# A change to a kernel

A Trainium2 kernel in Tile. Each change is traced through the code before it is run; then its result is given, and at the end why.

## The inputs

From the reference program:

~~~python
D_MODEL = 2048
BATCH = 1
SEQ = 512
DEPTH = 1
CHUNK = 64
EPS = 1e-6
MIX_WIDTH = D_MODEL
SSD_HEAD_DIM = 64
SSD_INNER = MIX_WIDTH // 2
SSD_HEADS = SSD_INNER // SSD_HEAD_DIM
SSD_GROUPS = 2
SSD_STATE = 128
SSD_CONV = 4
SSD_CONV_DIM = SSD_INNER + 2 * SSD_GROUPS * SSD_STATE
FOX_HEAD_DIM = 64
FOX_INNER = MIX_WIDTH - SSD_INNER
FOX_HEADS = FOX_INNER // FOX_HEAD_DIM
Q_BLOCK = 128
PEER_HEADS = 8
PEER_N_KEYS = 128
PEER_N_EXPERTS = PEER_N_KEYS * PEER_N_KEYS
PEER_KEY_DIM = 256
PEER_TOPK = 16
PEER_TOKEN_BLOCK = 128
IN_SPLITS = (SSD_INNER, SSD_CONV_DIM, SSD_HEADS, FOX_INNER, FOX_INNER, FOX_INNER, FOX_HEADS)
IN_PROJ_DIM = sum(IN_SPLITS)
kernel_name = "hymba_ssd_fox_peer_block"
_drawn_inputs = setup_inputs
def setup_inputs(seed: int = 0) -> dict:
    key = jax.random.key(seed)
    ks = jax.random.split(key, 20)
    f32 = jnp.float32
    nrm = lambda k, shape: jax.random.normal(k, shape, f32)
    dt0 = jnp.exp(jax.random.uniform(ks[5], (SSD_HEADS,), f32, np.log(1e-3), np.log(1e-1)))
    return {
        "x": nrm(ks[0], (BATCH, SEQ, D_MODEL)),
        "ln1_w": 1.0 + 0.02 * nrm(ks[1], (D_MODEL,)),
        "w_in": nrm(ks[2], (D_MODEL, IN_PROJ_DIM)) * D_MODEL ** -0.5,
        "conv_w": nrm(ks[3], (SSD_CONV, SSD_CONV_DIM)) * SSD_CONV ** -0.5,
        "conv_b": 0.02 * nrm(ks[4], (SSD_CONV_DIM,)),
        "dt_bias": dt0 + jnp.log(-jnp.expm1(-dt0)),
        "a_log": jnp.log(jax.random.uniform(ks[6], (SSD_HEADS,), f32, 1.0, 16.0)),
        "d_skip": 1.0 + 0.1 * nrm(ks[7], (SSD_HEADS,)),
        "ssd_norm_w": 1.0 + 0.02 * nrm(ks[8], (SSD_INNER,)),
        "fox_f_bias": jnp.linspace(1.0, 6.0, FOX_HEADS, dtype=f32) + 0.1 * nrm(ks[9], (FOX_HEADS,)),
        "w_out": nrm(ks[10], (MIX_WIDTH, D_MODEL)) * MIX_WIDTH ** -0.5,
        "ln2_w": 1.0 + 0.02 * nrm(ks[11], (D_MODEL,)),
        "peer_wq": nrm(ks[12], (D_MODEL, PEER_HEADS * PEER_KEY_DIM)) * D_MODEL ** -0.5,
        "peer_k1": nrm(ks[13], (PEER_HEADS, PEER_N_KEYS, PEER_KEY_DIM // 2)) * (PEER_KEY_DIM // 2) ** -0.5,
        "peer_k2": nrm(ks[14], (PEER_HEADS, PEER_N_KEYS, PEER_KEY_DIM // 2)) * (PEER_KEY_DIM // 2) ** -0.5,
        "peer_u": nrm(ks[15], (PEER_N_EXPERTS, D_MODEL)) * D_MODEL ** -0.5,
        "peer_v": nrm(ks[16], (PEER_N_EXPERTS, D_MODEL)) * PEER_HEADS ** -0.5,
        "lnf_w": 1.0 + 0.02 * nrm(ks[17], (D_MODEL,)),
    }
def setup_inputs(seed=0):
    import zlib
    import numpy as np
    out = dict(_drawn_inputs(seed))
    spreads = {}
    factors = {'ssd_norm_w': 8.366, 'lnf_w': 22.492, 'ln2_w': 14.494}
    for name, (base, spread) in spreads.items():
        noise = np.random.default_rng([zlib.crc32(name.encode()), seed]).standard_normal(out[name].shape)
        drawn = base * np.exp(spread * noise) if base else spread * noise
        out[name] = __import__('jax').numpy.asarray(drawn.astype(out[name].dtype))
    for name, factor in factors.items():
        out[name] = (out[name] * factor).astype(out[name].dtype)
    return out
~~~

## The kernel

This version passes the check below. Parts that the changes do not touch are left out, as marked.

~~~python
from contextlib import ExitStack
import numpy as np
import concourse.bass as bass
import concourse.tile as tile
from concourse import mybir
from concourse.masks import make_identity
F32 = mybir.dt.float32
F32R = mybir.dt.float32r
BF16 = mybir.dt.bfloat16
U32 = mybir.dt.uint32
AF = mybir.ActivationFunctionType
OP = mybir.AluOpType
AX = mybir.AxisListType
PSUM = bass.MemoryType.PSUM
DRAM = bass.MemoryType.DRAM
P = 128
T = 512
NT = 4
D = 2048
KC = 16
EPS = 1e-6
H = 16
HD = 64
PH = 8
TOPK = 16
NE = 16384
DT = 3
DN = DT * P
GB = 4
TG = 32
NTG = DN // TG
NEG = -3.0e38
LATE = 11
G_FIRST = 0.6
G_LAST = 0.6
LAG = 1
SIDE0 = -20.0
SIDE = 1.6
CAND = [16, 8, 5, 4, 3, 2, 2, 2] + [1] * 8
COFF = [int(s) for s in np.cumsum([0] + CAND)]
NCAND = COFF[-1]
B_DTF, B_SSD, B_QK, NWT = 0, 1, 13, 29
def bcast(ap, offset, dims):
    return bass.AP(tensor=ap.tensor, offset=ap.offset + offset, ap=[[0, P]] + dims)
class K:
    def __init__(self, tc, io, out, stop=None, dbg=None):
        self.tc, self.nc, self.io, self.out = tc, tc.nc, io, out
        self.stop, self.dbg = stop, dbg or {}
    def pool(self, es, name, bufs=1, space=None, **kw):
        if space is not None:
            kw["space"] = space
        if space is not DRAM:
            kw["reuse_waits"] = "tile"
        return es.enter_context(self.tc.tile_pool(name=name, bufs=bufs, **kw))
    def wload(self, src, shape, eng):
        nc = self.nc
        br, bh, bl = self.w_bufs
        raw = self.wp.tile(shape, F32, name="w_raw", tag="w_raw", bufs=br)
        nc.sync.dma_start(raw, src)
        hi = self.wp.tile(shape, F32R, name="w_hi", tag="w_hi", bufs=bh)
        lo = self.wp.tile(shape, F32R, name="w_lo", tag="w_lo", bufs=bl)
        nc.scalar.activation(hi, raw, AF.Copy)
        sub = eng.tensor_sub(lo, raw, hi.bitcast(F32))
        if eng is nc.gpsimd:
            self.pace = sub.ins
        else:
            self.pace_v = sub.ins
        return hi, lo
    def wpieces(self, src, n, piece, engines=None):
        nk, w = piece
        for i, k0 in enumerate(range(0, n, nk)):
            eng = engines[i % len(engines)] if engines else self.nc.vector
            hi, lo = self.wload(src[:, k0:k0 + nk, :], [P, nk, w], eng)
            for k in range(nk):
                yield k0 + k, hi[:, k, :], lo[:, k, :]
    def project_t(self, src, Th, Tl, ps=None):
        nc = self.nc
        if ps is None:
            ps = self.pp.tile([P, T], F32, name="mm", tag="mm", bufs=4)
        for kc, wh, wl in self.wpieces(src, KC, (8, P)):
            nc.tensor.matmul(ps, wh, Th[:, kc, :], start=(kc == 0), stop=False)
            nc.tensor.matmul(ps, wh, Tl[:, kc, :], start=False, stop=False)
            nc.tensor.matmul(ps, wl, Th[:, kc, :], start=False, stop=(kc == KC - 1))
        return ps
    def project_n(self, src, Th, Tl):
        nc = self.nc
        ps = [self.pp.tile([P, 512], F32, name="mm", tag="mm", bufs=4) for _ in range(NT)]
        for kc, wh, wl in self.wpieces(src, KC, (2, 512)):
            for t in range(NT):
                s = slice(t * P, (t + 1) * P)
                nc.tensor.matmul(ps[t], Th[:, kc, s], wh, start=(kc == 0), stop=False)
                nc.tensor.matmul(ps[t], Th[:, kc, s], wl, start=False, stop=False)
                nc.tensor.matmul(ps[t], Tl[:, kc, s], wh, start=False, stop=(kc == KC - 1))
        return ps
    def rstd(self, pool, ss, n, w, tag):
        nc = self.nc
        v = pool.tile([P, w], F32, name="rs_v", tag=tag + "v", bufs=2)
        r = pool.tile([P, w], F32, name="rs_r", tag=tag + "r", bufs=2)
        q = pool.tile([P, w], F32, name="rs_q", tag=tag + "q", bufs=2)
        nc.vector.tensor_scalar(v, ss, 1.0 / n, EPS, op0=OP.mult, op1=OP.add)
        nc.gpsimd.tensor_tensor(r, v, self.mhalf[:, :w], op=OP.pow)
        nc.vector.tensor_mul(q, r, r)
        nc.vector.tensor_mul(q, q, v)
        nc.vector.tensor_scalar(q, q, -0.5, 1.5, op0=OP.mult, op1=OP.add)
        nc.vector.tensor_mul(r, r, q)
        return r
    def to_T(self, src, t, Th, Tl, k0=0, n=KC):
        nc = self.nc
        for b in range(0, n, 4):
            tp = self.pp.tile([P, 4, P], F32, name="tp", tag="tp", bufs=2)
            for j in range(4):
                nc.tensor.transpose(tp[:, j, :], src[:, (b + j) * P:(b + j + 1) * P], self.ident)
            hs = Th[:, k0 + b:k0 + b + 4, t * P:(t + 1) * P]
            nc.scalar.activation(hs, tp, AF.Copy)
            nc.vector.tensor_sub(Tl[:, k0 + b:k0 + b + 4, t * P:(t + 1) * P], tp, hs.bitcast(F32))
    def lnrow(self, w):
        r = self.bp.tile([P, D], F32, name="lnrow", tag="lnrow", bufs=1)
        self.nc.sync.dma_start(r, bcast(w, 0, [[1, D]]))
        return r
    def new_T(self):
        return (self.tpool.tile([P, KC, T], F32R, name="T_hi", tag="T_hi", bufs=1),
                self.tpool.tile([P, KC, T], F32R, name="T_lo", tag="T_lo", bufs=1))
    def build(self):
        tc, nc = self.tc, self.nc
        with ExitStack() as es:
# ... lines 126 to 129 left out
            with ExitStack() as es_mid:
                with ExitStack() as es2:
# ... lines 132 to 134 left out
                    with ExitStack() as es3:
                        self.bp = self.pool(es3, "big")
                        self.front()
                        if self.stop == "front":
                            return
                        self.mid_split()
                    self.mid_out(es_mid)
                self.t2 = self.pool(es, "t2")
                self.sx = self.pool(es, "sx")
                self.mid_norm()
            self.wp = self.pool(es, "wpool2")
# ... lines 146 to 152 left out
    def dump(self, name, tile_ap):
        if name in self.dbg:
            self.nc.sync.dma_start(self.dbg[name], tile_ap)
    def consts(self):
        nc, io, cp = self.nc, self.io, self.cp
        self.ident = cp.tile([P, P], F32, name="ident")
        make_identity(nc, self.ident)
        self.identb = cp.tile([P, P], BF16, name="identb")
        nc.vector.tensor_copy(self.identb, self.ident)
        self.maskb = cp.tile([P, P], BF16, name="maskb")
# ... lines 163 to 165 left out
        self.maskT = cp.tile([P, P], F32, name="maskT")
# ... lines 167 to 169 left out
        self.iota = cp.tile([P, P], F32, name="iota")
        nc.gpsimd.iota(self.iota, pattern=[[1, P]], base=0, channel_multiplier=0,
                       allow_small_or_imprecise_dtypes=True)
        self.mhalf = cp.tile([P, 4], F32, name="mhalf")
        nc.vector.memset(self.mhalf, -0.5)
        self.convw = cp.tile([P, 12, 4], F32, name="convw")
        nc.scalar.dma_start(self.convw, io["conv_w"])
        self.convb = cp.tile([P, 12], F32, name="convb")
        nc.scalar.dma_start(self.convb, io["conv_b"])
        self.bias = cp.tile([64, 1], F32, name="bias")
# ... lines 180 to 182 left out
        self.sgn = cp.tile([64, 1], F32, name="sgn")
        nc.vector.memset(self.sgn[0:32, :], 1.0)
        nc.vector.memset(self.sgn[32:64, :], -1.0)
        self.alog = cp.tile([16, 1], F32, name="alog")
        nc.scalar.dma_start(self.alog, io["a_log"])
        self.dskip = cp.tile([P, H], F32, name="dskip")
        nc.scalar.dma_start(self.dskip, bcast(io["d_skip"], 0, [[1, H]]))
    def front(self):
        tc, nc, io = self.tc, self.nc, self.io
        Th, Tl = self.new_T()
        self.mixn = self.bp.tile([P, NT, 1024], F32, name="mixn", tag="mixn")
        self.mixf = self.bp.tile([P, 8, T], F32, name="mixf", tag="mixf")
        ln1 = self.lnrow(io["ln1_w"])
        with ExitStack() as es:
            xp = self.pool(es, "xp")
            for t in range(NT):
                xt = xp.tile([P, D], F32, name="xt", tag="xt", bufs=2)
                nc.sync.dma_start(xt, io["x"][t])
                jk = xp.tile([P, D], BF16, name="jk", tag="jk", bufs=2)
                ss = xp.tile([P, 1], F32, name="ss", tag="ss", bufs=2)
                nc.scalar.activation(jk, xt, AF.Square, accum_out=ss)
                r = self.rstd(xp, ss, D, 1, "n1")
                nc.vector.scalar_tensor_tensor(xt, xt, r, ln1, op0=OP.mult, op1=OP.mult)
                self.to_T(xt, t, Th, Tl)
            self.dtf(Th, Tl, xp)
        with ExitStack() as es:
            sp = self.pool(es, "ssd")
            for g in range(2):
                self.ssd(g, Th, Tl, sp)
        self.fox_v(Th, Tl)
        with ExitStack() as es:
            fp = self.pool(es, "fox")
            for hp in range(8):
                self.fox(hp, Th, Tl, fp)
        self.dump("mixn", self.mixn)
        self.dump("mixf", self.mixf)
    def dtf(self, Th, Tl, xp):
        nc, io, cp = self.nc, self.io, self.cp
        ps = self.project_t(io["wT"][B_DTF], Th, Tl)
        N = 64
        new = lambda n: xp.tile([N, T], F32, name=n, tag=n)
        v, e, s, s2, p = new("dv"), new("de"), new("dsx"), new("ds2"), new("dp")
        nc.vector.tensor_scalar(v, ps[:N, :], self.bias, self.sgn, op0=OP.add, op1=OP.mult)
        nc.vector.scalar_tensor_tensor(e, v, -1.0, v, op0=OP.mult, op1=OP.max)
        nc.scalar.activation(e, e, AF.Exp, scale=-1.0)
        nc.vector.tensor_scalar(s, e, 2.0, None, op0=OP.add)
        nc.vector.reciprocal(s, s)
        nc.vector.tensor_mul(s, s, e)
        nc.vector.tensor_mul(s2, s, s)
        nc.vector.tensor_scalar(p, s2, 1.0 / 19, None, op0=OP.mult)
        for c in (17, 15, 13, 11, 9, 7, 5, 3):
            nc.vector.scalar_tensor_tensor(p, p, 1.0 / c, s2, op0=OP.add, op1=OP.mult)
        nc.vector.scalar_tensor_tensor(p, p, 1.0, s, op0=OP.add, op1=OP.mult)
        nc.vector.tensor_scalar(p, p, 2.0, None, op0=OP.mult)
        sp = xp.tile([N, T], F32, name="softp")
        nc.vector.scalar_tensor_tensor(sp, v, 0.0, p, op0=OP.max, op1=OP.add)
        ab = xp.tile([N, T], F32, name="ab")
        nc.vector.memset(ab, 0.0)
        A = xp.tile([16, 1], F32, name="Aneg")
        nc.scalar.activation(A, self.alog, AF.Exp)
        nc.vector.tensor_scalar(e[0:16, :], sp[0:16, :], A, -1.0, op0=OP.mult, op1=OP.mult)
        ones = xp.tile([N, T], F32, name="ones", tag="ones")
        nc.vector.memset(ones, 1.0)
        for c in range(NT):
            s_ = slice(c * P, (c + 1) * P)
            nc.vector.tensor_tensor_scan(ab[0:16, s_], ones[0:16, s_], e[0:16, s_], 0.0,
                                         op0=OP.mult, op1=OP.add)
        nc.vector.tensor_tensor_scan(ab[32:48, :], ones[32:48, :], sp[32:48, :], 0.0,
                                     op0=OP.mult, op1=OP.subtract)
        self.rows = self.dp.tile([N, T], F32, name="rows")
        nc.scalar.dma_start(self.rows, ab)
        self.nab = cp.tile([P, NT, N], F32, name="nab")
        self.nsp = cp.tile([P, NT, N], F32, name="nsp")
        for src, dst in ((ab, self.nab), (sp, self.nsp)):
            tp = self.pp.tile([P, NT, N], F32, name="tp", tag="tp", bufs=2)
            for c in range(NT):
                nc.tensor.transpose(tp[:, c, :], src[:, c * P:(c + 1) * P], self.ident[:N, :N])
            nc.vector.tensor_copy(dst, tp)
        self.eac = cp.tile([P, NT, H], F32, name="eac")
        nc.scalar.activation(self.eac, self.nab[:, :, 0:16], AF.Exp)
        self.dump("ab", ab)
        self.dump("sp", sp)
    def conv(self, blk, ps, pool, tag):
        nc = self.nc
        acc = pool.tile([P, T], F32, name="cv_" + tag, tag="cv_" + tag, bufs=2 if tag == "x" else 1)
        w = lambda k: self.convw[:, blk, k:k + 1]
        nc.vector.tensor_scalar(acc, ps, w(3), self.convb[:, blk:blk + 1], op0=OP.mult, op1=OP.add)
        for k in range(3):
            n = 3 - k
            nc.vector.scalar_tensor_tensor(acc[:, n:], ps[:, :T - n], w(k), acc[:, n:],
                                           op0=OP.mult, op1=OP.add)
        nc.scalar.activation(acc, acc, AF.Silu)
        return acc
    def ssd(self, g, Th, Tl, sp):
        nc, io = self.nc, self.io
        wT = io["wT"]
        b0 = B_SSD + 6 * g
        R = 8
        CT = self.conv(10 + g, self.project_t(wT[b0 + 1], Th, Tl), sp, "C")
        BT = self.conv(8 + g, self.project_t(wT[b0], Th, Tl), sp, "B")
        Bn = sp.tile([P, NT, P], F32, name="Bn", tag="Bn")
        tp = self.pp.tile([P, NT, P], F32, name="tp", tag="tp", bufs=2)
# ... lines 285 to 287 left out
        xs = sp.tile([P, NT, 512], F32, name="xs", tag="xs")
        for j in range(4):
            xT = self.conv(4 * g + j, self.project_t(wT[b0 + 2 + j], Th, Tl), sp, "x")
            tp = self.pp.tile([P, NT, P], F32, name="tp", tag="tp", bufs=2)
# ... lines 292 to 298 left out
        nw = sp.tile([P, 512], F32, name="nw", tag="nw")
        nc.sync.dma_start(nw, bcast(io["ssd_norm_w"], g * 512, [[1, 512]]))
        ss = sp.tile([P, NT], F32, name="sss", tag="sss")
# ... lines 302 to 304 left out
        for c in range(NT):
            arow = sp.tile([P, R, P], F32, name="arow", tag="arow", bufs=1)
# ... lines 307 to 309 left out
            cd = sp.tile([P, R], F32, name="cd", tag="cd", bufs=2)
            dc = sp.tile([P, R], F32, name="dc", tag="dc", bufs=2)
# ... lines 312 to 317 left out
            cb = self.pp.tile([P, P], F32, name="at", tag="at", bufs=2)
            cs = slice(c * P, (c + 1) * P)
            nc.tensor.matmul(cb, BT[:, cs], CT[:, cs], start=True, stop=True)
            cbm = sp.tile([P, P], F32, name="cbm", tag="cbm", bufs=2)
            nc.vector.tensor_mul(cbm, cb, self.maskT)
            M = sp.tile([P, R, P], F32, name="M", tag="M", bufs=1)
            nc.vector.tensor_mul(M, arow, cbm[:, None, :].to_broadcast([P, R, P]))
            xdt = sp.tile([P, 512], F32, name="xdt", tag="xdt", bufs=1)
            nc.vector.tensor_mul(hv(xdt), hv(xs[:, c, :]), hb(dtn))
            yd = self.pp.tile([P, 512], F32, name="at", tag="at", bufs=2)
# ... lines 328 to 330 left out
            y = sp.tile([P, 512], F32, name="y", tag="y", bufs=2)
            nc.vector.tensor_mul(hv(y), hv(xs[:, c, :]), hb(self.dskip[:, g * R:(g + 1) * R]))
            nc.vector.tensor_add(y, y, yd)
            if c:
                yo = self.pp.tile([P, 512], F32, name="at", tag="at", bufs=2)
                nc.tensor.matmul(yo, CT[:, cs], prev, start=True, stop=True)
                tmp = sp.tile([P, 512], F32, name="yt", tag="yt", bufs=1)
                nc.vector.tensor_mul(hv(tmp), hv(yo), hb(self.eac[:, c, g * R:(g + 1) * R]))
                nc.vector.tensor_add(y, y, tmp)
            if c < NT - 1:
                nc.vector.tensor_mul(hv(xdt), hv(xdt), hb(dc))
                st = self.pp.tile([P, 512], F32, name="at", tag="at", bufs=2)
                nc.tensor.matmul(st, Bn[:, c, :], xdt, start=True, stop=True)
                new = sp.tile([P, 512], F32, name="prev", tag="prev", bufs=2)
# ... lines 345 to 356 left out
    def fox_v(self, Th, Tl):
        nc = self.nc
        self.vn = self.bp.tile([P, NT, 1024], F32, name="vn", tag="vn")
        for i in range(2):
            ps = self.project_n(self.io["wN"][2 + i], Th, Tl)
            for t in range(NT):
                nc.scalar.activation(self.vn[:, t, i * 512:(i + 1) * 512], ps[t], AF.Copy)
    def fox(self, hp, Th, Tl, fp):
        nc, io = self.nc, self.io
        q = fp.tile([P, T], F32, name="fq", tag="fq", bufs=2)
        k = fp.tile([P, T], F32, name="fk", tag="fk", bufs=2)
        nc.scalar.activation(q, self.project_t(io["wT"][B_QK + 2 * hp], Th, Tl), AF.Copy, scale=HD ** -0.5)
        nc.scalar.activation(k, self.project_t(io["wT"][B_QK + 2 * hp + 1], Th, Tl), AF.Copy)
        yT = self.pp.tile([P, T], F32, name="mm", tag="mm", bufs=4)
        for hh in range(2):
            h = 2 * hp + hh
            rs = slice(hh * HD, (hh + 1) * HD)
            crow = fp.tile([P, T], F32, name="crow", tag="crow", bufs=2)
            nc.sync.dma_start(crow, bcast(self.rows, (32 + h) * T, [[1, T]]))
            pT = fp.tile([P, NT, T], F32, name="pT", tag="pT", bufs=2)
            for t in range(NT):
                qe = (t + 1) * P
                S = self.pp.tile([P, T], F32, name="at", tag="at", bufs=2)
                ts_ = slice(t * P, qe)
                nc.tensor.matmul(S[:, :qe], q[rs, ts_], k[rs, :qe], start=True, stop=False,
                                 skip_group_check=True)
                nc.tensor.matmul(S[:, ts_], self.identb, self.maskb, start=False, stop=True,
                                 skip_group_check=True)
                pr = fp.tile([P, T], F32, name="pr", tag="pr", bufs=3)
                nc.vector.scalar_tensor_tensor(pr[:, :qe], S[:, :qe], self.nab[:, t, 32 + h:33 + h],
                                               crow[:, :qe], op0=OP.add, op1=OP.subtract)
                mx = fp.tile([P, 1], F32, name="mx", tag="mx", bufs=4)
                nc.vector.tensor_reduce(mx, pr[:, :qe], axis=AX.X, op=OP.max, negate=True)
                sm = fp.tile([P, 1], F32, name="sm", tag="sm", bufs=4)
                nc.scalar.activation(pr[:, :qe], pr[:, :qe], AF.Exp, bias=mx, accum_out=sm)
                nc.vector.reciprocal(sm, sm)
                nc.vector.tensor_scalar(pr[:, :qe], pr[:, :qe], sm, None, op0=OP.mult)
                tp = self.pp.tile([P, NT, P], F32, name="tp", tag="tp", bufs=2)
                for c in range(t + 1):
                    nc.tensor.transpose(tp[:, c, :], pr[:, c * P:(c + 1) * P], self.ident)
                nc.scalar.activation(pT[:, :t + 1, ts_], tp[:, :t + 1, :], AF.Copy)
                for c in range(t + 1):
                    nc.tensor.matmul(yT[rs, ts_], self.vn[:, c, h * HD:(h + 1) * HD], pT[:, c, ts_],
                                     start=(c == 0), stop=(c == t), skip_group_check=True)
        nc.vector.tensor_copy(self.mixf[:, hp, :], yT)
    def mid_split(self):
        nc = self.nc
        self.mixT = Th, Tl = self.new_T()
        for t in range(NT):
            self.to_T(self.mixn[:, t, :], t, Th, Tl, 0, 8)
        for c in range(8):
            nc.scalar.activation(Th[:, 8 + c, :], self.mixf[:, c, :], AF.Copy)
            nc.vector.tensor_sub(Tl[:, 8 + c, :], self.mixf[:, c, :], Th[:, 8 + c, :].bitcast(F32))
    def mid_out(self, es):
        nc, io = self.nc, self.io
        mp = self.mp = self.pool(es, "mid", side="right")
        self.ln2 = mp.tile([P, D], F32, name="ln2")
        nc.sync.dma_start(self.ln2, bcast(io["ln2_w"], 0, [[1, D]]))
        self.x1d = [self.dp.tile([P, D], F32, name=f"x1d{t}") for t in range(NT)]
        self.x1 = x1 = [mp.tile([P, D], F32, name=f"x1_{t}") for t in range(NT)]
        self.ss2 = ss = [mp.tile([P, 4], F32, name=f"ss2_{t}") for t in range(NT)]
        for dc in range(4):
            cs = slice(dc * 512, (dc + 1) * 512)
            for t in range(NT):
                nc.sync.dma_start(x1[t][:, cs], io["x"][t][:, cs])
            ps = self.project_n(io["wo"][dc], *self.mixT)
            for t in range(NT):
                nc.vector.tensor_add(x1[t][:, cs], x1[t][:, cs], ps[t])
                nc.scalar.dma_start(self.x1d[t][:, cs], x1[t][:, cs])
                jk = mp.tile([P, 512], BF16, name="jk2", tag="jk2", bufs=2)
                nc.scalar.activation(jk, x1[t][:, cs], AF.Square, accum_out=ss[t][:, dc:dc + 1])
    def mid_norm(self):
        nc, mp, x1 = self.nc, self.mp, self.x1
        self.T2 = [self.t2.tile([P, KC, DN], F32R, name=f"T2{n}") for n in "hl"]
        self.T3 = [self.sx.tile([P, KC, P], F32R, name=f"T3{n}", tag="row", bufs=2) for n in "hl"]
        self.h2n = self.sx.tile([P, D], F32, name="h2n")
        for t in range(NT):
            sm = mp.tile([P, 1], F32, name="sm2", tag="sm2", bufs=2)
            nc.vector.reduce_sum(sm, self.ss2[t], axis=AX.X)
            r = self.rstd(mp, sm, D, 1, "n2")
            o = self.h2n if t == DT else x1[t]
            nc.vector.scalar_tensor_tensor(o, x1[t], r, self.ln2, op0=OP.mult, op1=OP.mult)
            if t < DT:
                self.to_T(o, t, *self.T2)
            else:
                self.to_T(o, 0, *self.T3)
    def scores(self, tk):
        nc, io = self.nc, self.io
        kT = self.sx.tile([P, 16, P], F32, name="kT", tag="S", bufs=4)
        nc.sync.dma_start(kT, io["kT"])
        v = [tk.tile([P, PH, 2, TOPK], F32, name=f"tk_v{t}") for t in range(NT)]
        iu = [tk.tile([P, PH, 2, TOPK], U32, name=f"tk_iu{t}") for t in range(NT)]
        for c4 in range(4):
            qp = [self.pp.tile([P, DN], F32, name="mm", tag="mm", bufs=4) for _ in range(4)]
            q3 = self.pp.tile([P, 512], F32, name="at", tag="at", bufs=2)
            for kc, wh, wl in self.wpieces(io["wq"][c4], KC, (2, 512), (nc.vector, nc.gpsimd)):
                f, l = kc == 0, kc == KC - 1
                for j in range(4):
                    c = slice(j * P, (j + 1) * P)
                    nc.tensor.matmul(qp[j], wh[:, c], self.T2[0][:, kc, :], start=f, stop=False)
                    nc.tensor.matmul(qp[j], wh[:, c], self.T2[1][:, kc, :], start=False, stop=False)
                    nc.tensor.matmul(qp[j], wl[:, c], self.T2[0][:, kc, :], start=False, stop=l)
                nc.tensor.matmul(q3, self.T3[0][:, kc, :], wh, start=f, stop=False)
                nc.tensor.matmul(q3, self.T3[0][:, kc, :], wl, start=False, stop=False)
                nc.tensor.matmul(q3, self.T3[1][:, kc, :], wh, start=False, stop=l)
            qn = tk.tile([P, 512], F32, name="qn", tag="tk_oh", bufs=5)
            nc.scalar.activation(qn, q3, AF.Copy)
            tp = self.pp.tile([P, 4, P], F32, name="tp", tag="tp", bufs=2)
            for j in range(4):
                nc.tensor.transpose(tp[:, j, :], qn[:, j * P:(j + 1) * P], self.ident)
            for j in range(4):
                hh = c4 * 4 + j
                q = tk.tile([P, T], F32, name="pq", tag="tk_oh", bufs=5)
                nc.scalar.activation(q[:, :DN], qp[j], AF.Copy)
                nc.scalar.activation(q[:, DN:], tp[:, j, :], AF.Copy)
                sp = self.pp.tile([P, NT, P], F32, name="at", tag="at", bufs=2)
                for t in range(NT):
                    nc.tensor.matmul(sp[:, t, :], q[:, t * P:(t + 1) * P], kT[:, hh, :], start=True, stop=True)
                S = tk.tile([P, NT, P], F32, name="S", tag="tk_oh", bufs=5)
                nc.scalar.activation(S, sp, AF.Copy)
                for t in (3, 0, 1, 2):
                    self.top16(tk, S[:, t, :], v[t][:, hh // 2, hh % 2, :], iu[t][:, hh // 2, hh % 2, :], "mr1")
        return v, iu
    def top16(self, pool, S, v, i, tag):
        nc = self.nc
        w = S.shape[-1]
        s2 = pool.tile([P, w], F32, name="mr", tag=tag, bufs=2)
        nc.vector.max(out=v[:, 0:8], in_=S)
        nc.vector.max_index(out=i[:, 0:8], in_max=v[:, 0:8], in_values=S)
        nc.vector.match_replace(out=s2, in_to_replace=v[:, 0:8], in_values=S, imm_value=NEG)
        nc.vector.max(out=v[:, 8:16], in_=s2)
        nc.vector.max_index(out=i[:, 8:16], in_max=v[:, 8:16], in_values=s2)
    def topk(self, t, up, v, iu, res):
        nc = self.nc
        new = lambda n, shape, dt=F32, b=1: up.tile(shape, dt, name=n, tag=n, bufs=b)
# ... lines 492 to 496 left out
        for src, dst in ((v, cand), (ix, code)):
# ... lines 498 to 523 left out
        sm = new("tk_sm", [P, PH])
        nc.vector.reduce_sum(sm, g, axis=AX.X)
# ... lines 526 to 533 left out
    def gates(self, t, up, res):
        nc = self.nc
        new = lambda n, shape, dt=F32, b=1: up.tile(shape, dt, name=n, tag=n, bufs=b)
# ... lines 537 to 542 left out
        def turn():
            tp = self.pp.tile([P, 3, P], F32, name="tp", tag="tp", bufs=2)
            for j, src in enumerate((fi[:, 0, :], fi[:, 1, :], res["g"])):
                nc.tensor.transpose(tp[:, j, :], src, self.ident)
            nc.scalar.activation(tr, tp, AF.Copy)
        yield 1.0, turn
        yield None, None
        for p in range(P // TG):
            gb = [self.sx.tile([P, 64, TG], F32, name="gb", tag="S", bufs=4) for _ in range(2)]
            for k4 in range(0, TG, 4):
                A = up.tile([P, 4, P], F32, name="ga_A", tag="tk_oh", bufs=5)
                B = up.tile([P, 4, P], F32, name="ga_B", tag="tk_oh", bufs=5)
# ... lines 555 to 560 left out
                def mm(A=A, B=B, k4=k4, gb=gb, p=p):
                    tag = "at" if k4 % 8 else "tp"
                    ps = self.pp.tile([P, 4, P], F32, name=tag, tag=tag, bufs=2)
                    for k in range(4):
                        nc.tensor.matmul(ps[:, k, :], B[:, k, :], A[:, k, :], start=True, stop=True)
                    for i in range(2):
                        nc.scalar.activation(gb[i][:, :, k4:k4 + 4],
                                             ps[:, :, i * 64:(i + 1) * 64].rearrange("p k n -> p n k"), AF.Copy)
                    if k4 + 4 == TG:
                        for i in range(2):
                            nc.scalar.dma_start(self.Gd[:, t * (P // TG) + p, i * 64:(i + 1) * 64, :], gb[i])
                yield 1.6, mm
    def gather(self):
        nc, io = self.nc, self.io
        act = self.cp.tile([P, P], F32, name="act")
        def rows(src, j):
            row = self.sx.tile([P, D], F32, name="row", tag="row", bufs=2)
            with self.tc.issue_after(self.pace):
                nc.gpsimd.indirect_dma_start(out=row, out_offset=None, in_=src,
                                             in_offset=bass.IndirectOffsetOnAxis(ap=self.idx3[:, j:j + 1], axis=0))
            return row
        def dot(row, j):
            nc.vector.scalar_tensor_tensor(row, row, 1.0, self.h2n, op0=OP.mult, op1=OP.mult,
                                           accum_out=act[:, j:j + 1])
        def add(row, j):
            nc.vector.scalar_tensor_tensor(self.x2[DT], row, act[:, j:j + 1], self.x2[DT],
                                           op0=OP.mult, op1=OP.add)
        for src, use in ((io["u"], dot), (io["v"], add)):
# ... lines 589 to 599 left out
    def peer_init(self):
        self.NG = P // GB
        self.Gd = self.dp.tile([P, NTG, P, TG], F32, name="Gd")
        self.Ad = {}
        self.idx3 = self.cp.tile([P, P], U32, name="idx3")
        self.g3 = self.cp.tile([P, P], F32, name="g3")
        self.ga = None
        self.left = 2 * P
        self.todo = LATE * GB * (G_FIRST + G_LAST) + (self.NG - LATE) * GB * 2
        self.owed = 0.0
    def tick(self, share=1.0):
        self.todo -= share
        if self.ga is None:
            return
        self.owed += share * self.left / max(self.todo - 2, 1)
        while self.owed >= 1 and self.left:
            self.owed -= 1
            self.left -= 1
            next(self.ga, None)
    def up(self, gi, engines, side=None):
        nc = self.nc
        Th, Tl = self.T2
        A = self.sx.tile([P, GB, DN], F32, name="A", tag="A", bufs=2)
        for i in range(GB):
            ps = self.pp.tile([P, DN], F32, name="at", tag="at", bufs=2) if side is None else \
                self.pp.tile([P, DN], F32, name="mm", tag="mm", bufs=4)
# ... lines 626 to 634 left out
    def peer_prologue(self, tk, top):
# ... lines 636 to 657 left out
        m, state, later = main(), {"due": SIDE0, "on": True}, []
        def side():
            for w in later[:]:
                w[0] -= 1
# ... lines 662 to 674 left out
        with self.tc.manual_schedule(engines={nc.tensor.engine}):
            while state["on"]:
                A = self.up(gi, (nc.gpsimd,), side)
                self.Ad[gi] = self.dp.tile([P, GB, DN], F32, name=f"Ad{gi}")
# ... lines 679 to 681 left out
    def down(self, gi, A, fu, share=1.0):
        nc, io = self.nc, self.io
        G = fu.tile([P, NTG, GB, TG], F32, name="G", tag="G", bufs=1)
# ... lines 685 to 687 left out
        Wh = fu.tile([P, GB, DN], F32R, name="Wh", tag="Wh", bufs=2)
        Wl = fu.tile([P, GB, DN], F32R, name="Wl", tag="Wl", bufs=2)
        nc.scalar.activation(Wh, A, AF.Copy)
        nc.vector.tensor_sub(Wl, A, Wh.bitcast(F32))
        rows = io["v"][gi * GB * P:(gi + 1) * GB * P, :].rearrange("(b p) d -> p b d", p=P)
        for dc in range(4):
# ... lines 694 to 696 left out
            for t in range(DT):
                ps = self.pp.tile([P, 512], F32, name="mm", tag="mm", bufs=4)
# ... lines 699 to 706 left out
    def peer(self, es, first):
        nc, io = self.nc, self.io
        fu = self.pool(es, "fu")
        self.x2 = [self.sx.tile([P, D], F32, name="x2", tag="S", bufs=4) for _ in range(NT)]
        for t in range(NT):
            nc.scalar.dma_start(self.x2[t], self.x1d[t])
        before = None
        for gi in range(first, self.NG):
            A = self.up(gi, (nc.vector, nc.gpsimd))
# ... lines 716 to 718 left out
        for gi in range(first):
            A = self.sx.tile([P, GB, DN], F32, name="A", tag="A", bufs=2)
# ... lines 721 to 726 left out
        lnf = self.sx.tile([P, D], F32, name="lnf", tag="row", bufs=2)
        nc.scalar.dma_start(lnf, bcast(io["lnf_w"], 0, [[1, D]]))
        for t in (DT,) + tuple(range(DT)):
            x2 = self.x2[t]
            sm = fu.tile([P, 1], F32, name="sm3", tag="sm3", bufs=2)
            jk = self.sx.tile([P, D], BF16, name="jk3", tag="row", bufs=2)
# ... lines 733 to 736 left out
def build(tc, io, out, stop=None, dbg=None):
    K(tc, io, out, stop, dbg).build()
def layout(a):
# ... lines 740 to 750 left out
    t3 = lambda m: m.reshape(KC, P, -1).transpose(1, 0, 2)
# ... lines 752 to 755 left out
    out["wo"] = np.stack([t3(f["w_out"][:, i * 512:(i + 1) * 512]) for i in range(4)])
# ... lines 757 to 770 left out
def kernel(**inputs):
# ... lines 772 to 774 left out
    arrays, io = {}, {}
    for name, a in layout(inputs).items():
        arrays[f"in_{name}_dram"] = a
        io[name] = nc.dram_tensor(f"in_{name}_dram", a.shape, mybir.dt.from_np(a.dtype),
                                  kind="ExternalInput").ap()
    out = nc.dram_tensor("out_0_dram", (NT, P, D), F32, kind="ExternalOutput").ap()
# ... lines 781 to 785 left out
~~~

## The check

Each version is built for the chip and then run in the instruction-level simulator with its race detector on. The run must end, and the outputs must be finite and agree with the reference within bounds. A version can fail by a data race, a semaphore race, a deadlock, NaN or inf, wrong values, a read of memory that it has not written, or a refusal by the build. The simulator fills memory that was never written with NaN and refuses most reads of bytes that still belong to an earlier tile. Tile gives a tile its slot at its first write; tiles of one tag take their slots in the order in which the code first writes them, while other ready work may be reordered; a deadlock over slots is found when the kernel is built.

## Change 1, to the kernel above

~~~diff
--- before.py
+++ after.py
@@ -73,16 +73,17 @@
             hi, lo = self.wload(src[:, k0:k0 + nk, :], [P, nk, w], eng)
             for k in range(nk):
                 yield k0 + k, hi[:, k, :], lo[:, k, :]
-    def project_t(self, src, Th, Tl, ps=None):
-        nc = self.nc
-        if ps is None:
-            ps = self.pp.tile([P, T], F32, name="mm", tag="mm", bufs=4)
+    def project_t(self, src, Th, Tl, slot=None):
+        nc = self.nc
+        ps = self.pp.tile([P, T], F32, name="mm", tag="mm", bufs=4)
         for kc, wh, wl in self.wpieces(src, KC, (8, P)):
             nc.tensor.matmul(ps, wh, Th[:, kc, :], start=(kc == 0), stop=False)
             nc.tensor.matmul(ps, wh, Tl[:, kc, :], start=False, stop=False)
             nc.tensor.matmul(ps, wl, Th[:, kc, :], start=False, stop=(kc == KC - 1))
+            if slot and kc % 4 == 3:
+                slot()
         return ps
-    def project_n(self, src, Th, Tl):
+    def project_n(self, src, Th, Tl, slot=None):
         nc = self.nc
         ps = [self.pp.tile([P, 512], F32, name="mm", tag="mm", bufs=4) for _ in range(NT)]
         for kc, wh, wl in self.wpieces(src, KC, (2, 512)):
@@ -91,6 +92,8 @@
                 nc.tensor.matmul(ps[t], Th[:, kc, s], wh, start=(kc == 0), stop=False)
                 nc.tensor.matmul(ps[t], Th[:, kc, s], wl, start=False, stop=False)
                 nc.tensor.matmul(ps[t], Tl[:, kc, s], wh, start=False, stop=(kc == KC - 1))
+            if slot:
+                slot(kc)
         return ps
     def rstd(self, pool, ss, n, w, tag):
         nc = self.nc
@@ -134,12 +137,10 @@
                     self.tpool = self.pool(es2, "tpool")
                     with ExitStack() as es3:
                         self.bp = self.pool(es3, "big")
-                        self.front()
-                        if self.stop == "front":
-                            return
-                        self.mid_split()
-                    self.mid_out(es_mid)
-                self.t2 = self.pool(es, "t2")
+                        with ExitStack() as es_fox:
+                            self.front(es_fox)
+                            first = self.mid_first(es)
+                    self.mid(es_mid, es, first)
                 self.sx = self.pool(es, "sx")
                 self.mid_norm()
             self.wp = self.pool(es, "wpool2")
@@ -187,33 +188,42 @@
         nc.scalar.dma_start(self.alog, io["a_log"])
         self.dskip = cp.tile([P, H], F32, name="dskip")
         nc.scalar.dma_start(self.dskip, bcast(io["d_skip"], 0, [[1, H]]))
-    def front(self):
+    def front(self, es_fox):
         tc, nc, io = self.tc, self.nc, self.io
         Th, Tl = self.new_T()
         self.mixn = self.bp.tile([P, NT, 1024], F32, name="mixn", tag="mixn")
         self.mixf = self.bp.tile([P, 8, T], F32, name="mixf", tag="mixf")
-        ln1 = self.lnrow(io["ln1_w"])
         with ExitStack() as es:
             xp = self.pool(es, "xp")
             for t in range(NT):
-                xt = xp.tile([P, D], F32, name="xt", tag="xt", bufs=2)
-                nc.sync.dma_start(xt, io["x"][t])
-                jk = xp.tile([P, D], BF16, name="jk", tag="jk", bufs=2)
-                ss = xp.tile([P, 1], F32, name="ss", tag="ss", bufs=2)
-                nc.scalar.activation(jk, xt, AF.Square, accum_out=ss)
-                r = self.rstd(xp, ss, D, 1, "n1")
-                nc.vector.scalar_tensor_tensor(xt, xt, r, ln1, op0=OP.mult, op1=OP.mult)
-                self.to_T(xt, t, Th, Tl)
+                xt = xp.tile([P, D], F32, name="xt", tag="xt", bufs=3)
+                jk = xp.tile([P, 512], BF16, name="jk", tag="jk", bufs=2)
+                ss = xp.tile([P, 5], F32, name="ss", tag="ss", bufs=2)
+                for c in range(4):
+                    cs = slice(c * 512, (c + 1) * 512)
+                    nc.sync.dma_start(xt[:, cs], io["x"][t][:, cs])
+                    nc.scalar.activation(jk, xt[:, cs], AF.Square, accum_out=ss[:, c:c + 1])
+                if t == 0:
+                    ln1 = self.lnrow(io["ln1_w"])
+                nc.vector.reduce_sum(ss[:, 4:5], ss[:, 0:4], axis=AX.X)
+                r = self.rstd(xp, ss[:, 4:5], D, 1, "n1")
+                for c in range(4):
+                    cs = slice(c * 512, (c + 1) * 512)
+                    nc.vector.scalar_tensor_tensor(xt[:, cs], xt[:, cs], r, ln1[:, cs], op0=OP.mult, op1=OP.mult)
+                    self.to_T(xt[:, cs], t, Th, Tl, 4 * c, 4)
             self.dtf(Th, Tl, xp)
         with ExitStack() as es:
             sp = self.pool(es, "ssd")
             for g in range(2):
                 self.ssd(g, Th, Tl, sp)
         self.fox_v(Th, Tl)
-        with ExitStack() as es:
-            fp = self.pool(es, "fox")
-            for hp in range(8):
-                self.fox(hp, Th, Tl, fp)
+        fp = self.pool(es_fox, "fox")
+        self.fox_steps = self.fox(fp)
+        qk = self.fox_qk(0, Th, Tl, fp, None)
+        for hp in range(8):
+            self.fox_in = (hp,) + qk
+            if hp < 7:
+                qk = self.fox_qk(hp + 1, Th, Tl, fp, lambda: next(self.fox_steps, None))
         self.dump("mixn", self.mixn)
         self.dump("mixf", self.mixf)
     def dtf(self, Th, Tl, xp):
@@ -361,85 +371,128 @@
             ps = self.project_n(self.io["wN"][2 + i], Th, Tl)
             for t in range(NT):
                 nc.scalar.activation(self.vn[:, t, i * 512:(i + 1) * 512], ps[t], AF.Copy)
-    def fox(self, hp, Th, Tl, fp):
+    def fox_qk(self, hp, Th, Tl, fp, slot):
         nc, io = self.nc, self.io
         q = fp.tile([P, T], F32, name="fq", tag="fq", bufs=2)
         k = fp.tile([P, T], F32, name="fk", tag="fk", bufs=2)
-        nc.scalar.activation(q, self.project_t(io["wT"][B_QK + 2 * hp], Th, Tl), AF.Copy, scale=HD ** -0.5)
-        nc.scalar.activation(k, self.project_t(io["wT"][B_QK + 2 * hp + 1], Th, Tl), AF.Copy)
-        yT = self.pp.tile([P, T], F32, name="mm", tag="mm", bufs=4)
-        for hh in range(2):
+        nc.scalar.activation(q, self.project_t(io["wT"][B_QK + 2 * hp], Th, Tl, slot), AF.Copy, scale=HD ** -0.5)
+        nc.scalar.activation(k, self.project_t(io["wT"][B_QK + 2 * hp + 1], Th, Tl, slot), AF.Copy)
+        return q, k
+    def fox(self, fp):
+        nc = self.nc
+        waiting = []
+        def unit(hp, q, k, hh, t, crow):
             h = 2 * hp + hh
             rs = slice(hh * HD, (hh + 1) * HD)
-            crow = fp.tile([P, T], F32, name="crow", tag="crow", bufs=2)
-            nc.sync.dma_start(crow, bcast(self.rows, (32 + h) * T, [[1, T]]))
-            pT = fp.tile([P, NT, T], F32, name="pT", tag="pT", bufs=2)
-            for t in range(NT):
-                qe = (t + 1) * P
-                S = self.pp.tile([P, T], F32, name="at", tag="at", bufs=2)
-                ts_ = slice(t * P, qe)
-                nc.tensor.matmul(S[:, :qe], q[rs, ts_], k[rs, :qe], start=True, stop=False,
-                                 skip_group_check=True)
-                nc.tensor.matmul(S[:, ts_], self.identb, self.maskb, start=False, stop=True,
-                                 skip_group_check=True)
-                pr = fp.tile([P, T], F32, name="pr", tag="pr", bufs=3)
-                nc.vector.scalar_tensor_tensor(pr[:, :qe], S[:, :qe], self.nab[:, t, 32 + h:33 + h],
-                                               crow[:, :qe], op0=OP.add, op1=OP.subtract)
-                mx = fp.tile([P, 1], F32, name="mx", tag="mx", bufs=4)
-                nc.vector.tensor_reduce(mx, pr[:, :qe], axis=AX.X, op=OP.max, negate=True)
-                sm = fp.tile([P, 1], F32, name="sm", tag="sm", bufs=4)
-                nc.scalar.activation(pr[:, :qe], pr[:, :qe], AF.Exp, bias=mx, accum_out=sm)
-                nc.vector.reciprocal(sm, sm)
-                nc.vector.tensor_scalar(pr[:, :qe], pr[:, :qe], sm, None, op0=OP.mult)
-                tp = self.pp.tile([P, NT, P], F32, name="tp", tag="tp", bufs=2)
-                for c in range(t + 1):
-                    nc.tensor.transpose(tp[:, c, :], pr[:, c * P:(c + 1) * P], self.ident)
-                nc.scalar.activation(pT[:, :t + 1, ts_], tp[:, :t + 1, :], AF.Copy)
-                for c in range(t + 1):
-                    nc.tensor.matmul(yT[rs, ts_], self.vn[:, c, h * HD:(h + 1) * HD], pT[:, c, ts_],
-                                     start=(c == 0), stop=(c == t), skip_group_check=True)
-        nc.vector.tensor_copy(self.mixf[:, hp, :], yT)
-    def mid_split(self):
-        nc = self.nc
+            qe = (t + 1) * P
+            ts_ = slice(t * P, qe)
+            S = self.pp.tile([P, T], F32, name="at", tag="at", bufs=2)
+            nc.tensor.matmul(S[:, :qe], q[rs, ts_], k[rs, :qe], start=True, stop=False, skip_group_check=True)
+            nc.tensor.matmul(S[:, ts_], self.identb, self.maskb, start=False, stop=True, skip_group_check=True)
+            pr = fp.tile([P, T], F32, name="pr", tag="pr", bufs=4)
+            nc.vector.scalar_tensor_tensor(pr[:, :qe], S[:, :qe], self.nab[:, t, 32 + h:33 + h],
+                                           crow[:, :qe], op0=OP.add, op1=OP.subtract)
+            mx = fp.tile([P, 1], F32, name="mx", tag="mx", bufs=4)
+            nc.vector.tensor_reduce(mx, pr[:, :qe], axis=AX.X, op=OP.max, negate=True)
+            sm = fp.tile([P, 1], F32, name="sm", tag="sm", bufs=4)
+            nc.scalar.activation(pr[:, :qe], pr[:, :qe], AF.Exp, bias=mx, accum_out=sm)
+            nc.vector.reciprocal(sm, sm)
+            nc.vector.tensor_scalar(pr[:, :qe], pr[:, :qe], sm, None, op0=OP.mult)
+            yield
+            yield
+            tp = self.pp.tile([P, NT, P], F32, name="tp", tag="tp", bufs=2)
+            for c in range(t + 1):
+                nc.tensor.transpose(tp[:, c, :], pr[:, c * P:(c + 1) * P], self.ident)
+            pT = fp.tile([P, NT, P], F32, name="pT", tag="pT", bufs=3)
+            nc.scalar.activation(pT[:, :t + 1, :], tp[:, :t + 1, :], AF.Copy)
+            yield
+            yT = self.pp.tile([P, P], F32, name="tp", tag="tp", bufs=2)
+            for c in range(t + 1):
+                nc.tensor.matmul(yT[rs, :], self.vn[:, c, h * HD:(h + 1) * HD], pT[:, c, :],
+                                 start=(c == 0), stop=(c == t), skip_group_check=True)
+            nc.vector.tensor_copy(self.mixf[rs, hp, ts_], yT[rs, :])
+        def advance():
+            for u in waiting[:]:
+                if next(u, 0) == 0:
+                    waiting.remove(u)
+        while True:
+            hp, q, k = self.fox_in
+            for hh in range(2):
+                crow = fp.tile([P, T], F32, name="crow", tag="crow", bufs=2)
+                nc.sync.dma_start(crow, bcast(self.rows, (32 + 2 * hp + hh) * T, [[1, T]]))
+                for t in range(NT):
+                    advance()
+                    waiting.append(unit(hp, q, k, hh, t, crow))
+                    next(waiting[-1])
+                    yield
+            if hp == 7:
+                break
+        while waiting:
+            advance()
+            yield
+    def mid_first(self, es):
+        nc, io = self.nc, self.io
         self.mixT = Th, Tl = self.new_T()
+        def split(slot, c):
+            nc.scalar.activation(Th[:, slot, :], self.mixf[:, c, :], AF.Copy)
+            nc.vector.tensor_sub(Tl[:, slot, :], self.mixf[:, c, :], Th[:, slot, :].bitcast(F32))
+        for c in range(7):
+            split(c, c)
+        def slot(kc):
+            if kc < 4:
+                for t in (2 * (kc % 2), 2 * (kc % 2) + 1):
+                    self.to_T(self.mixn[:, t, (kc // 2) * 512:(kc // 2 + 1) * 512], t, Th, Tl, 7 + 4 * (kc // 2), 4)
+            if next(self.fox_steps, 0) == 0 and not done:
+                done.append(1)
+                split(15, 7)
+        done = []
+        self.hp = self.pool(es, "h2p", side="right")
+        self.xin = self.hp.tile([P, NT, 512], F32, name="xin", tag="h2n", bufs=1)
         for t in range(NT):
-            self.to_T(self.mixn[:, t, :], t, Th, Tl, 0, 8)
-        for c in range(8):
-            nc.scalar.activation(Th[:, 8 + c, :], self.mixf[:, c, :], AF.Copy)
-            nc.vector.tensor_sub(Tl[:, 8 + c, :], self.mixf[:, c, :], Th[:, 8 + c, :].bitcast(F32))
-    def mid_out(self, es):
+            nc.sync.dma_start(self.xin[:, t, :], io["x"][t][:, 0:512])
+        return self.project_n(io["wo"][0], Th, Tl, slot)
+    def mid(self, es, es_t2, first):
         nc, io = self.nc, self.io
+        self.t2 = self.pool(es_t2, "t2", side="right")
         mp = self.mp = self.pool(es, "mid", side="right")
-        self.ln2 = mp.tile([P, D], F32, name="ln2")
-        nc.sync.dma_start(self.ln2, bcast(io["ln2_w"], 0, [[1, D]]))
+        ln2 = mp.tile([P, D], F32, name="ln2")
+        nc.sync.dma_start(ln2, bcast(io["ln2_w"], 0, [[1, D]]))
         self.x1d = [self.dp.tile([P, D], F32, name=f"x1d{t}") for t in range(NT)]
         self.x1 = x1 = [mp.tile([P, D], F32, name=f"x1_{t}") for t in range(NT)]
-        self.ss2 = ss = [mp.tile([P, 4], F32, name=f"ss2_{t}") for t in range(NT)]
+        self.ss2 = ss = mp.tile([P, NT, 4], F32, name="ss2")
         for dc in range(4):
             cs = slice(dc * 512, (dc + 1) * 512)
+            if dc:
+                for t in range(NT):
+                    nc.sync.dma_start(x1[t][:, cs], io["x"][t][:, cs])
+            ps = self.project_n(io["wo"][dc], *self.mixT) if dc else first
             for t in range(NT):
-                nc.sync.dma_start(x1[t][:, cs], io["x"][t][:, cs])
-            ps = self.project_n(io["wo"][dc], *self.mixT)
-            for t in range(NT):
-                nc.vector.tensor_add(x1[t][:, cs], x1[t][:, cs], ps[t])
+                nc.vector.tensor_add(x1[t][:, cs], x1[t][:, cs] if dc else self.xin[:, t, :], ps[t])
                 nc.scalar.dma_start(self.x1d[t][:, cs], x1[t][:, cs])
                 jk = mp.tile([P, 512], BF16, name="jk2", tag="jk2", bufs=2)
-                nc.scalar.activation(jk, x1[t][:, cs], AF.Square, accum_out=ss[t][:, dc:dc + 1])
+                nc.scalar.activation(jk, x1[t][:, cs], AF.Square, accum_out=ss[:, t, dc:dc + 1])
+                eng = nc.gpsimd if dc < 3 else nc.vector
+                eng.tensor_mul(x1[t][:, cs], x1[t][:, cs], ln2[:, cs])
     def mid_norm(self):
         nc, mp, x1 = self.nc, self.mp, self.x1
         self.T2 = [self.t2.tile([P, KC, DN], F32R, name=f"T2{n}") for n in "hl"]
         self.T3 = [self.sx.tile([P, KC, P], F32R, name=f"T3{n}", tag="row", bufs=2) for n in "hl"]
-        self.h2n = self.sx.tile([P, D], F32, name="h2n")
+        self.h2n = self.hp.tile([P, D], F32, name="h2n", tag="h2n", bufs=1)
+        sm = mp.tile([P, NT], F32, name="sm2")
+        nc.vector.reduce_sum(sm, self.ss2, axis=AX.X)
+        r = self.rstd(mp, sm, D, NT, "n2")
         for t in range(NT):
-            sm = mp.tile([P, 1], F32, name="sm2", tag="sm2", bufs=2)
-            nc.vector.reduce_sum(sm, self.ss2[t], axis=AX.X)
-            r = self.rstd(mp, sm, D, 1, "n2")
             o = self.h2n if t == DT else x1[t]
-            nc.vector.scalar_tensor_tensor(o, x1[t], r, self.ln2, op0=OP.mult, op1=OP.mult)
-            if t < DT:
-                self.to_T(o, t, *self.T2)
-            else:
-                self.to_T(o, 0, *self.T3)
+            for c in range(4):
+                cs = slice(c * 512, (c + 1) * 512)
+                if c < 2:
+                    nc.scalar.activation(o[:, cs], x1[t][:, cs], AF.Copy, scale=r[:, t:t + 1])
+                else:
+                    nc.vector.tensor_scalar(o[:, cs], x1[t][:, cs], r[:, t:t + 1], None, op0=OP.mult)
+                if t < DT:
+                    self.to_T(o[:, cs], t, *self.T2, 4 * c, 4)
+                else:
+                    self.to_T(o[:, cs], 0, *self.T3, 4 * c, 4)
     def scores(self, tk):
         nc, io = self.nc, self.io
         kT = self.sx.tile([P, 16, P], F32, name="kT", tag="S", bufs=4)
@@ -753,7 +806,8 @@
     out["wT"] = np.stack([t3(c) for c in cols])
     nat = [w[:, s:s + 512] for s in (0, 512, 4624, 5136)]
     out["wN"] = np.stack([t3(c) for c in nat])
-    out["wo"] = np.stack([t3(f["w_out"][:, i * 512:(i + 1) * 512]) for i in range(4)])
+    order = [8, 9, 10, 11, 12, 13, 14, 0, 1, 2, 3, 4, 5, 6, 7, 15]
+    out["wo"] = np.stack([t3(f["w_out"][:, i * 512:(i + 1) * 512])[:, order, :] for i in range(4)])
     out["wq"] = np.stack([t3(f["peer_wq"][:, i * 512:(i + 1) * 512]) for i in range(4)])
     out["x"] = f["x"].reshape(NT, P, D)
     out["conv_w"] = f["conv_w"].reshape(4, 12, P).transpose(2, 1, 0)
~~~

### Trace

1. Hunks in order.
 - `project_t`/`project_n`: `ps` parameter dropped from the first, callback `slot` added to both (kc 3, 7, 11, 15 in the first; every kc in the second). Tag "mm", 4 PSUM banks.
 - `build`: `front(es_fox)`, `mid_first(es)`, then `mid(es_mid, es, first)`; `t2` is opened earlier.
 - `front`: `xt` bufs 3, loads and norm in 512-column pieces, `ss` [P, 5]; fox becomes a generator stepped by `slot`.
 - `fox_qk`/`fox`: units with three yields; `pr` bufs 4, `pT` [P, NT, P] bufs 3, `yT` moved to tag "tp".
 - `mid_first`: T slots 0..6 from `mixf` 0..6, slots 7..14 from `mixn`, slot 15 from `mixf` 7; `xin` in right-side pool "h2p".
 - `mid`: `t2` and "mid" on the right; `ss2` [P, NT, 4]; `ln2` multiplied in early.
 - `mid_norm`: one `rstd` of width 4, scaling in pieces.
 - `layout`: rows of `wo` permuted by `order`.

2. `front`, norm part. For t=0 the pieces c=0..3 write `ss[:, 0:4]`, then `reduce_sum(ss[:, 4:5], ss[:, 0:4])` writes column 4, which `rstd` reads. `ln1` is created at t=0 before its first use and persists in Python. `self.to_T(xt[:, cs], t, Th, Tl, 4 * c, 4)` runs b=0 only: source columns 0..511 of the piece, destination slots 4c..4c+3. At c=3 that is 12..15. All 16 slots are covered. Closed.

3. PSUM slots during the interleave. Could a slot callback need a bank that the open projection holds? `project_t` holds one "mm" and `project_n` holds four. Units take only "at" for `S` and "tp" for `tp` and `yT`. Each "tp" tile gets its copy-out in the same phase, so two slots suffice. `S` is evacuated by `scalar_tensor_tensor` in its own phase. No cycle.

4. Accumulation in `yT[rs, :]`. Each tile has one group on one half of the partitions, with `start=(c == 0)`. The copy reads the same `rs` rows only. On `S`, the mask matmul accumulates into columns already written under `start=True`. Closed.

5. Generator count. `wpieces(src, KC, (8, P))` yields 16 kc values, and `kc % 4 == 3` holds for 4 of them, so one `fox_qk` gives 2 × 4 = 8 calls. One hp in `fox` yields 2 × 4 = 8 times. At hp=0 `fox_in` is hp 0 and calls 1..8 start units 1..8. `fox_in` is then hp 1, and call 9 reads it. The two stay aligned. `fox_qk(hp + 1)` runs for hp 0..6, giving 56 calls; units 49..56 belong to hp 6. At hp=7 only `fox_in` is set, with no step.

6. Unit lifetime. `next(waiting[-1])` runs a new unit to its first yield. The first later `advance()` takes it to the second yield. The next does the transposes and `pT`. The third runs `yT` and `nc.vector.tensor_copy(self.mixf[rs, hp, ts_], yT[rs, :])`. A unit started on call n therefore writes `mixf` on call n+3. Since `advance()` precedes the append, no unit moves twice in its starting call. `next(u, 0) == 0` is false for a yielded None, so removal happens only at the end.

7. Do all reads in `mid_first` follow the writes? It begins with `for c in range(7): split(c, c)`, immediately after 56 calls. For c=0..5 the last unit is 48, finished on call 51, so those are written. For c=6 the units are:
 - 49..52 (hh=0, t=0..3), finished on calls 52..55: rows 0..63, all columns written;
 - 53 (hh=1, t=0), finished on call 56: rows 64..127, columns 0..127 written;
 - 54, 55, 56 (hh=1, t=1, 2, 3), due on calls 57, 58, 59: rows 64..127, columns 128..511 not written.
 `split(6, 6)` traces `nc.scalar.activation(Th[:, slot, :], self.mixf[:, c, :], AF.Copy)` over all 128 partitions and all 512 columns.

8. Could anything still write those bytes first? Calls 57 onward come from `slot` inside `project_n(io["wo"][0], ...)`, after the splits in program order. Tile takes dependencies from traced order, so the late copies become writes that wait for the split's read. The scheduler cannot place them before it. No other line writes `mixf`, which is allocated once with its own tag. Chunk 6 is never split again; the only later split is `split(15, 7)`. So 64 partitions × 384 columns are read unwritten on every schedule. The value also goes into `Th`/`Tl` slot 6 and, at kc=6, into all of the `wo` products for tokens 128..511.

9. Which memory lies there? `mixf` sits in "big", with no earlier printed tile at those bytes; "xp", "ssd" and "fox" open while "big" is live. The bytes are thus never-written ones, NaN in the simulator, and the fault is at the read itself, before any output.

10. Remaining places in `mid_first`. kc 0 and 1 fill slots 7..10 for t 0,1 then 2,3; kc 2 and 3 fill 11..14, all before kc=7. Calls 57..64 (kc 0..7) start the hp 7 units. The drain takes calls 65..67, and call 68 (kc=11) returns 0 and runs `split(15, 7)`, before kc=15 reads slot 15. This last chunk does wait for its units, unlike chunk 6. `order` matches: slots 0..6 hold rows 8..14, 7..14 hold rows 0..7, and 15 holds 15.

11. Reuse of T. The second `new_T` takes the single "T_hi"/"T_lo" slots; the last readers of the old ones are the hp 7 projections, traced earlier. Closed by Tile's release.

12. `mid` and `mid_norm`. For dc=0 `x1` is written from `self.xin` plus `first`. The square reads `x1` before the `ln2` product, and the store to `x1d` is also traced before it. The GpSimd product touches SBUF only. `rstd` of width 4 uses `self.mhalf[:, :4]`, of width 4. `h2n` shares its slot with `xin`, whose last read is at dc=0. Closed.

13. Space. The `mid` phase holds T 64 KiB, `t2` 48, "h2p" 8, "mid" about 42, 162 KiB in all; front holds T 64, "big" 56 and "xp" about 42, also 162. `w_bufs` and the opening of the other pools are in lines left out, so the total cannot be formed. The right-side pools open h2p, t2, mid and close mid first, in stack order.

14. Weighing. The uninitialised read of step 7 is certain on every schedule, because three hp 6 units are still in the pipeline when chunk 6 is split. A space refusal is only possible and has no support in the printed lines. NaN downstream is a consequence of that read. The forecast is a read of memory never written.

Verdict before the run: it reads memory that it has not written, or goes out of bounds (chance of passing: 4 in 100).

### Result

The version read memory that it had not written, or went out of bounds.

~~~text
RuntimeError: Attempt to read data for sbuf tensor mixf_109 (id: 21) accessed memory that's partially uninitialized
~~~

## Trying a fix

Step 7 found this fault. The message's tensor `mixf_109` is the `mixf` tile read by `split(6, 6)`, before calls 57 to 59 have written rows 64..127, columns 128..511. Its number 109 and id 21 only label the tensor. That split has to follow call 59, made at kc=2.

~~~diff
--- before.py
+++ after.py
@@ -437,5 +437,5 @@
             nc.scalar.activation(Th[:, slot, :], self.mixf[:, c, :], AF.Copy)
             nc.vector.tensor_sub(Tl[:, slot, :], self.mixf[:, c, :], Th[:, slot, :].bitcast(F32))
-        for c in range(7):
+        for c in range(6):
             split(c, c)
         def slot(kc):
@@ -446,4 +446,6 @@
                 done.append(1)
                 split(15, 7)
+            if kc == 2:
+                split(6, 6)
         done = []
         self.hp = self.pool(es, "h2p", side="right")
~~~

At kc=2 the callback first makes call 59, which copies unit 56 into `mixf`, and then splits chunk 6. Slot 6 is first multiplied at kc=6, so its write comes before its use. Chunks 0..5 were complete by call 51, and chunk 7 keeps its own wait. No tile or space is added. The remaining risk is a second fault that this read hid, or pool space in the left-out lines. Chance of passing: 88 in 100.

The patched version passed the check.

The run confirms that delaying the split of chunk 6 to kc=2, after call 59, removes the read and that the kernel then passes; the patched version was not run on a chip. The patch cures the fault. It keeps the interleave and gives up only the early split of chunk 6. Moving `split(6, 6)` to the callback at kc 3, 4 or 5 would also do, since slot 6 is read at kc=6.

## Why change 1 failed

Tile orders conflicting accesses as the code traces them, so by itself it makes a read wait only for writes traced earlier. A read traced before the only writes of its bytes becomes a read of unwritten memory, by which a version can fail the check, as this activation does. That a read of unwritten memory fails comes from the check as stated and from the message; the program order comes from the code.

Before the change `fox` was an ordinary call that ended with `nc.vector.tensor_copy(self.mixf[:, hp, :], yT)`, and `mid_split` came after all eight calls.

A chip would be harmed too (not run): the late copies are traced after the read, so `Th` and `Tl` take whatever bytes lay there into the `wo` products of tokens 128 to 511.

The trace in hindsight. Step 7 decided it, resting on the call count of step 5 and the n+3 delay of step 6; all three recount correctly. Step 10's count for the last chunk also holds. The space sums of step 13 cover only printed pools, and step 9 judged earlier owners of the bytes from printed tiles; the message settles the latter. The pass of the patched version settles, for the simulator, the doubts on PSUM slots, T reuse, pool order and space. No second fault showed.

To carry over. When a computation is turned into a generator pipeline stepped from another loop, count the steps made before each consumer, add the stage delay of the last unit, and check that a consumer traced straight after the loop reads only finished units.
